# A change to a kernel

A Trainium2 kernel in raw Bass. Each change is traced through the code before it is run; then its result is given, and at the end why.

## The inputs

From the reference program:

~~~python
D_MODEL = 1024
BATCH = 1
SEQ = 512
DEPTH = 1
DEC_BATCH = 8
DEC_SEQ = 1
PAST_LEN = 1024
PAGE_SIZE = 128
D_RNN = D_MODEL
LRU_BLOCKS = 16
LRU_BW = D_RNN // LRU_BLOCKS
CONV_W = 4
LRU_C = 8.0
N_HEADS = 8
HEAD_DIM = 64
N_KV = 2
GROUP = N_HEADS // N_KV
D_Q = N_HEADS * HEAD_DIM
D_KV = N_KV * HEAD_DIM
ROPE_DIM = HEAD_DIM // 4
ROPE_THETA = 500000.0
CMP_LEN = 32
CMP_STRIDE = 16
CMP_HID = 256
SLC_BLOCK = 64
N_SEL = 16
WINDOW = 512
Q_BLOCK = 64
N_EXPERTS = 32
TOP_K = 4
D_FF = D_MODEL
SWIGLU_LIMIT = 7.0
SWIGLU_ALPHA = 1.702
EPS = 1e-6
NEG = -1e30
BIG = 1e30
kernel_name = 'hawk_nsa_moe_step'
~~~

The reference program's inputs, by name, type and shape:

~~~text
x_prompt: float32 [1, 512, 1024]
x_sample: float32 [8, 1, 1024]
page_table: int32 [8, 8]
cache_k_cmp: float32 [1, 80, 128, 2, 64]
cache_v_cmp: float32 [1, 80, 128, 2, 64]
cache_k_slc: float32 [1, 80, 128, 2, 64]
cache_v_slc: float32 [1, 80, 128, 2, 64]
cache_k_win: float32 [1, 8, 512, 2, 64]
cache_v_win: float32 [1, 8, 512, 2, 64]
state_h: float32 [1, 8, 1024]
state_conv: float32 [1, 8, 3, 1024]
g_mix: float32 [1, 1024]
w_in: float32 [1, 1024, 5400]
conv_w: float32 [1, 4, 1024]
conv_b: float32 [1, 1024]
lru_wa: float32 [1, 16, 64, 64]
lru_ba: float32 [1, 16, 64]
lru_wx: float32 [1, 16, 64, 64]
lru_bx: float32 [1, 16, 64]
lru_lambda: float32 [1, 1024]
g_q: float32 [1, 64]
g_k_cmp: float32 [1, 64]
g_k_slc: float32 [1, 64]
g_k_win: float32 [1, 64]
cmp_pos_k: float32 [1, 32, 64]
cmp_w1_k: float32 [1, 32, 64, 256]
cmp_w2_k: float32 [1, 256, 64]
cmp_pos_v: float32 [1, 32, 64]
cmp_w1_v: float32 [1, 32, 64, 256]
cmp_w2_v: float32 [1, 256, 64]
w_proj_a: float32 [1, 1024, 1024]
w_proj_b: float32 [1, 512, 1024]
w_out: float32 [1, 1024, 1024]
g_ffn: float32 [1, 1024]
router_w: float32 [1, 1024, 32]
router_b: float32 [1, 32]
exp_w_up: float32 [1, 32, 1024, 2048]
exp_b_up: float32 [1, 32, 2048]
exp_w_down: float32 [1, 32, 1024, 1024]
exp_b_down: float32 [1, 32, 1024]
~~~

## The kernel

This version passes the check below. Parts that the changes do not touch are left out, as marked.

~~~python
from contextlib import ExitStack
import math
import numpy as np
import concourse.bass as bass
from concourse import mybir
ALU = mybir.AluOpType
ACT = mybir.ActivationFunctionType
AX = mybir.AxisListType.X
F32 = mybir.dt.float32
I32 = mybir.dt.int32
U32 = mybir.dt.uint32
F32R = mybir.dt.float32r
P = 128
D = 1024
KD = D // P
NPR = 512
NSA = 8
NT = NPR + NSA
HN = NT // 2
QT_N = NPR // P
TT = QT_N + 1
PAST = 1024
PAGE = 128
NPG = PAST // PAGE
NPAGES = NSA * NPG
HD = 64
NKV = 2
NG = 4
NH = NKV * NG
NROW = NSA * NH
NHN = NH + 3 * NKV
QC = NH * HD
KVC = 6 * NKV * HD
TC = QC + KVC + 3 * NH
LP = 8
NCH = 32
CHS = PAST // 16
CF = 256
WIN = 512
NE = 32
TOPK = 4
RT = 5
RN = NT // RT
SLOTS = 5 * P
TRASH = NT
SCALE = HD ** -0.5
NEG = -1e30
EPS = 1e-6
LIMIT = 7.0
ALPHA = 1.702
SLOT = 4096
NSLOT = 6
ROUTER_IN = 80
VC = 3 * NKV * HD
class Steps:
    def __init__(self, eng, own):
        self.eng, self.own, self.n, self.last = eng, own, {}, None
    def __call__(self, ins, sem=None):
        sem = self.own if sem is None else sem
        self.n[id(sem)] = self.n.get(id(sem), 0) + 1
        ins.then_inc(sem, 1)
        self.last = (sem, self.n[id(sem)])
    def settle(self):
        self.eng.wait_ge(*self.last)
def ring_plan():
    return [("ar0", 1), ("ag0", 1), ("ar1", 1), ("ag1", 1),
            ("xsk", 2), ("w1k", 1), ("xsv", 2), ("w1v", 1),
            ("kslc", 2), ("vslc", 2), ("kwin", 1), ("vwin", 1),
            ("ga0", 1), ("gb0", 1), ("pa0", 1), ("pb0", 1),
            ("ga1", 1), ("gb1", 1), ("pa1", 1), ("pb1", 1),
            ("wo0", 1), ("wo1", 1)]
def build(nc, d):
    ctx = ExitStack()
    with ctx:
        def sb(name, shape, dt=F32):
            return ctx.enter_context(nc.sbuf_tensor(name, shape, dt))
        def sem(name):
            return ctx.enter_context(nc.semaphore(name))
        def both(name, cols):
            with nc.sbuf_tensor(name, [P, cols], F32) as plain:
                pass
            return plain, ctx.enter_context(nc.sbuf_tensor(name + "_rounded", [P, cols], F32R))
# ... lines 83 to 93 left out
        ident = sb("ident", [P, P])
        SMALL = 1670
        small = sb("small", [P, SMALL])
        bank = ctx.enter_context(nc.psum_tensor("bank", [P, 8, 512], F32))
        at = [0]
        def part(n):
            at[0] += n
            assert at[0] <= SMALL
            return small[:, at[0] - n:at[0]]
# ... lines 103 to 129 left out
        ovf = part(2)
# ... lines 131 to 142 left out
        NFRONT = j
        eslot = [(NFRONT + c) % NSLOT for c in range(6)]
        ebase = [16 * loads[s] for s in eslot]
        def chunk(name, n=1):
            s = slot_of[name]
            return ring[:, s * SLOT:(s + n) * SLOT]
        def w8(name):
            return chunk(name).rearrange("p (k n) -> p k n", k=KD)
# ... lines 151 to 153 left out
        A = slab[:, 0:4 * NT].rearrange("p (m t) -> p m t", m=4)
        V = slab[:, 4 * NT:8 * NT].rearrange("p (m t) -> p m t", m=4)
        IX = slab[:, 8 * NT:12 * NT].rearrange("p (m t) -> p m t", m=4)
        Y = slab[:, 12 * NT:20 * NT].rearrange("p (m t) -> p m t", m=KD)
# ... lines 158 to 163 left out
        PR = slab[:, 0:2048].rearrange("p (b h k) -> p b h k", b=2, h=2)
        PT = slab[:, 2048:4096].rearrange("p (b h k) -> p b h k", b=2, h=2)
# ... lines 166 to 180 left out
        OA = [x.rearrange("p (g v e) -> p g v e", g=NG, v=NKV) for x in (qf[:, 576:1088], slab[:, 5120:5632])]
# ... lines 182 to 185 left out
        mb = slab[:, 5200:5200 + NT]
        sq_rows = oT_st[:, 0:D]
        xm = slab[:, 5120:5120 + 3 * D].rearrange("p (b n) -> p b n", b=3)
        tn = slab[:, 8288:8288 + 2048].rearrange("p (b n) -> p b n", b=2)
        kvf = kvraw[:, :, :].rearrange("p t c -> p (t c)")
        tT = kvf[:, 0:KD * P].rearrange("p (k t) -> p k t", k=KD)
        xr = kvf[:, 1024:1024 + 2048].rearrange("p (b n) -> p b n", b=2)
        lg = kvf[:, 3072:3072 + RT * NE].rearrange("p (t e) -> p t e", t=RT)
        oh = kvf[:, 3232:3232 + 4 * NE].rearrange("p (k e) -> p k e", k=4)
        gd = kvf[:, 3360:3360 + NE]
        gdT = kvf[:, 3392:3392 + P]
        rj = kvf[:, 3520:3520 + 128]
        gffn = qf[:, 0:D]
        bdn = qf[0:NE, D:2 * D]
        rw = oT_st[:, 0:0]
        qtf = qT[:, :, :].rearrange("p g t -> p (g t)")
        rwt = qtf[:, 0:KD * NE].rearrange("p (k e) -> p k e", k=KD)
        rcon = qtf[:, 256:256 + 4 * NE + 128 + 8]
        rbias, iota_e, slot_e, tri = rcon[:, 0:32], rcon[:, 32:64], rcon[:, 64:96], rcon[:, 96:96 + RN]
        tokid = rcon[:, 200:200 + RT].bitcast(I32)
        m4 = qtf[:, 520:520 + RT * NE].rearrange("p (t e) -> p t e", t=RT)
        mx8 = qtf[:, 680:680 + RT * 8].rearrange("p (t k) -> p t k", t=RT)
        ix8 = qtf[:, 720:720 + RT * 8].rearrange("p (t k) -> p t k", t=RT)
        ixf = qtf[:, 760:760 + RT * 4].rearrange("p (t k) -> p t k", t=RT)
        gate = qtf[:, 780:780 + RT * 4].rearrange("p (t k) -> p t k", t=RT)
        rs = qtf[:, 800:832]
        posn = qtf[:, 832:832 + RT * NE].rearrange("p (t e) -> p t e", t=RT)
        dst = qtf[:, 992:992 + RT * 4].rearrange("p (t k) -> p t k", t=RT)
        dsti = qtf[:, 1012:1012 + RT * 4].rearrange("p (t k) -> p t k", t=RT)
        pairs = qtf[:, 1032:1032 + RT * 8].rearrange("p (t k x) -> p t k x", t=RT, k=4)
        ohall = xn[:, 0:2, :].rearrange("p k t -> p (k t)")[:, 0:RT * 4 * NE]\
            .rearrange("p (t k e) -> p t k e", t=RT, k=4)
        bup = oT_st[:, D:D + 512].rearrange("p (e c) -> p e c", e=NE)
        GX = [slab[:, b * D:(b + 1) * D] for b in (0, 1)]
        XT = [slab[:, (2 + b) * D:(3 + b) * D].rearrange("p (k t) -> p k t", k=KD) for b in (0, 1)]
        HH, HL = [slab_r[:, (4 + b) * D:(5 + b) * D].rearrange("p (k t) -> p k t", k=KD) for b in (0, 1)]
        HHf = slab_r[:, 4 * D:5 * D].bitcast(F32)
        YR = [slab[:, (6 + b) * D:(7 + b) * D] for b in (0, 1)]
        AA = [slab[:, 8192 + b * 512:8704 + b * 512] for b in (0, 1)]
        UU = [slab[:, 9216 + b * 512:9728 + b * 512] for b in (0, 1)]
        SG = [wide[:, SLOT + b * 512:SLOT + (b + 1) * 512] for b in (0, 1)]
        bu2 = [wide[:, SLOT + 1024 + b * 16:SLOT + 1040 + b * 16] for b in (0, 1)]
        WH = [xn_r[:, 0:SLOT], wide_r[:, 0:SLOT]]
        WHf = [w.bitcast(F32) for w in WH]
        trow = nc.dram_tensor("token_rows", (NT + P, D), F32).ap()
        table = nc.dram_tensor("slot_table", (NE * SLOTS, 2), I32).ap()
        S = {n: sem(n) for n in """
# ... lines 233 to 240 left out
            ga_done pa_done gb_done pb_done sg_ready m_ready
            wo_done router_in xm_ready ss2 rstd2 t_ready t_turned t_copied lg_done ex_in ex_done gd_ready gd_turned
            gd_copied bd_done y0_ready m4_ready pos_done ent_ready table_in scattered bup_in ovf_ready
            xg_in ent_in x_turned xt_ready ring_used up_read sig_ready h_ready hh_ready hl_ready wh_ready wl_ready y_scaled y_added
            outs_done cache_out""".split()}
        x_rows_in, t_out = ([sem(f"{n}{b}") for b in (0, 1)] for n in ("x_rows_in", "t_out"))
        y0_out = [sem(f"y0_out{b}") for b in range(3)]
        x_in, wtok_in = ([sem(f"{n}{c}") for c in range(4)] for n in ("x_in", "wtok_in"))
        ring_in = [sem(f"ring_in{i}") for i in range(NSLOT)]
# ... lines 250 to 260 left out
        def halves(pair, n=HN):
            return bank[:, 2 * pair:2 * pair + 2, 0:n]
        def expert_slot(c):
            return ring[:, eslot[c] * SLOT:(eslot[c] + 1) * SLOT]
        def expert_slot_low(c):
            return ring_r[:, eslot[c] * SLOT:(eslot[c] + 1) * SLOT]
        def split(x):
            return x.rearrange("p (h t) -> p h t", h=2)
        def fraction(k):
            return P if k < QT_N else NSA
# ... lines 271 to 277 left out
        before = {}
# ... lines 279 to 285 left out
        def some_pages(eng, dst, pool, signal, first, n):
            with eng.Fori(first // 4, (first + n) // 4) as i:
                rows = [eng.value_load(pagetab[0:1, bass.ds(4 * i + u, 1)].bitcast(I32), min_val=0, max_val=d["n_phys"] - 1)
                        for u in range(4)]
                for u, page in enumerate(rows):
                    eng.dma_start(dst[:, bass.ds((4 * i + u) * P, P)], pool[bass.ds(page * P, P), :]).then_inc(signal, 16)
        @block.sync
        def _(sp):
# ... lines 294 to 297 left out
            def slots_free(name):
                for other in dict.fromkeys(before[name]):
                    sp.wait_ge(*frees[other])
            def load(name, src):
                slots_free(name)
                sp.dma_start(chunk(name)[:, 0:src.shape[1]], src).then_inc(ring_in[slot_of[name]], 16)
            def load_pages(name, pool, signal, pages=NPAGES):
                slots_free(name)
                some_pages(sp, chunk(name, 2), pool, signal, 0, pages)
# ... lines 307 to 336 left out
            def expert_chunk(e, c):
                dst = ring[:, eslot[c] * SLOT:(eslot[c] + 1) * SLOT]
                if c < 4:
                    q = order[c]
                    src = d["w_up"][bass.ds(e * D, D), q * 512:(q + 1) * 512].rearrange("(k p) n -> p k n", p=P)
                    dst = dst.rearrange("p (k n) -> p k n", k=KD)
                else:
                    src = d["w_down"][bass.ds(e * D + (c - 4) * 512, 512), :].rearrange("(f p) n -> p f n", p=P)
                    dst = dst.rearrange("p (f n) -> p f n", f=4)
                sp.dma_start(dst, src).then_inc(ring_in[eslot[c]], 16)
# ... lines 347 to 349 left out
            with sp.Fori(1, NE) as e:
                for c in range(6):
                    sp.wait_ge(S["ring_used"], 6 * e + c - 5)
                    expert_chunk(e, c)
            sp.wait_ge(S["ovf_ready"], 1)
            most = sp.value_load(ovf[0:1, 1:2].bitcast(I32), min_val=0, max_val=NT)
            with sp.If(most > P):
# ... lines 357 to 362 left out
        def _(pe):
            mm = pe.matmul
            def two_halves(pair, lhsT, rhs, first, last):
                for h in (0, 1):
                    r = mm(bank[:, 2 * pair + h, 0:HN], lhsT, rhs[:, h * HN:(h + 1) * HN], start=first, stop=last)
                return r
# ... lines 369 to 452 left out
            def hidden_prompt(v):
                w1 = chunk(("w1k", "w1v")[v]).rearrange("p (x l f) -> p x l f", x=2, l=LP)
                pe.wait_ge(S["xp_ready"], v + 1)
                for f in range(2):
                    if v or f:
                        pe.wait_ge(S["ghp_raw"], 2 * v + f)
                    for x in range(2):
                        for l in range(LP):
                            r = mm(bank[:, 6, 66 * x:66 * x + 66], w1[:, x, l, f * P:(f + 1) * P], xp[:, v, l, :],
                                   start=l == 0, stop=l == LP - 1)
                    r.then_inc(S["cp_done"], 1)
# ... lines 464 to 559 left out
            R = slice(0, NROW)
# ... lines 561 to 624 left out
            for m in range(KD):
                c = slice((m % 4) * P, (m % 4 + 1) * P)
                for x, (name, done, ks) in enumerate((("ga", "ga_done", KD), ("pa", "pa_done", KD),
# ... lines 628 to 645 left out
                    if m == 0 and x == 0:
                        pe.wait_ge(S["smp_dve"], 7)
                        pe.transpose(bank[0:HD, 7, 0:NROW], oS[R, :], ident[R, R]).then_inc(S["smp_pe"], 1)
            def out_rows(t):
                if t >= 2:
                    pe.wait_ge(S["xm_ready"], t - 1)
                for h in range(2):
                    w = w8(f"wo{h}")
                    if t == 0:
                        pe.wait_ge(ring_in[slot_of[f"wo{h}"]], count_of[f"wo{h}"])
                    for k in range(KD):
                        r = mm(bank[0:RN, 6 * (t % 2) + h, :], mT[:, k, t * RN:(t + 1) * RN], w[:, k, :],
                               start=k == 0, stop=k == KD - 1)
                r.then_inc(S["wo_done"], 1)
            def places(t):
                pe.wait_ge(S["m4_ready"], t + 1)
                if t == RT - 1:
                    pe.wait_ge(S["ent_ready"], t)
                for u in range(t + 1):
                    lhs = tri if u == t else onesm[:, 0:RN]
                    r = mm(bank[0:RN, 5, P:P + NE], lhs[0:RN, :], m4[0:RN, u, :], start=u == 0, stop=u == t)
                if t == RT - 1:
                    for u in range(RT):
                        r = mm(bank[0:RN, 5, P + NE:P + 2 * NE], onesm[0:RN, 0:RN], m4[0:RN, u, :],
                               start=u == 0, stop=u == RT - 1)
                r.then_inc(S["pos_done"], 1)
            def turn_tile(t):
                pe.wait_ge(S["t_ready"], t + 1)
                if t >= 2:
                    pe.wait_ge(S["y0_ready"], t - 1)
                for k in range(KD):
                    r = pe.transpose(bank[:, 2 + k // 4, (k % 4) * P:(k % 4) * P + RN], tn[0:RN, t % 2, k * P:(k + 1) * P],
                                     ident[0:RN, 0:RN])
                r.then_inc(S["t_turned"], 1)
            def logits(t):
                pe.wait_ge(S["t_copied"], t + 1)
                if t >= 1:
                    pe.wait_ge(S["m4_ready"], t)
                for k in range(KD):
                    r = mm(bank[0:RN, 4, t * NE:(t + 1) * NE], tT[:, k, 0:RN], rwt[:, k, :], start=k == 0, stop=k == KD - 1)
                r.then_inc(S["lg_done"], 1)
            def turn_gates(t):
                pe.wait_ge(S["gd_ready"], t + 1)
                pe.wait_ge(S["ent_ready"], t + 1)
                if t == RT - 1:
                    pe.wait_ge(S["ovf_ready"], 1)
                pe.transpose(bank[0:NE, 5, 0:RN], gd[0:RN, :], ident[0:RN, 0:RN]).then_inc(S["gd_turned"], 1)
            def down_biases(t):
                pe.wait_ge(S["gd_copied"], t + 1)
                if t == RT - 1:
                    pe.wait_ge(S["y0_ready"], t)
                for h in range(2):
                    r = mm(bank[0:RN, 2 + h, :], gdT[0:NE, 0:RN], bdn[:, h * 512:(h + 1) * 512], start=True, stop=True)
                r.then_inc(S["bd_done"], 1)
            pe.wait_ge(S["m_ready"], KD)
            for t in range(RT + 2):
                if t < RT:
                    out_rows(t)
                if t == 1:
                    pe.wait_ge(S["router_in"], ROUTER_IN)
                if t >= 2:
                    places(t - 2)
                if 1 <= t <= RT:
                    turn_tile(t - 1)
                if 2 <= t < RT:
                    turn_gates(t - 2)
                if 1 <= t <= RT:
                    logits(t - 1)
                if t >= RT:
                    turn_gates(t - 2)
                if t >= 2:
                    down_biases(t - 2)
            def turn_rows(n, par):
                pe.wait_ge(S["xg_in"], 16 * n + 16)
                pe.wait_ge(S["xt_ready"], n + 1)
                for k in range(KD):
                    r = pe.transpose(bank[:, 6 + k // 4, (k % 4) * P:(k % 4 + 1) * P], GX[par][:, k * P:(k + 1) * P], ident[:, :])
                r.then_inc(S["x_turned"], 1)
            def block_of(n, par, following):
                for c in range(4):
                    pe.wait_ge(ring_in[eslot[c]], 16 * n + 16 + ebase[c])
                    if c == 0:
                        pe.wait_ge(S["xt_ready"], n + 2)
                    pe.wait_ge(S["up_read"], 4 * n + c + 1)
                    w = ring[:, eslot[c] * SLOT:(eslot[c] + 1) * SLOT].rearrange("p (k n) -> p k n", k=KD)
                    for f in range(4):
                        for k in range(KD):
                            r = mm(bank[:, c, f * P:(f + 1) * P], w[:, k, f * P:(f + 1) * P], XT[par][:, k, :],
                                   start=k == 0, stop=k == KD - 1)
                    r.then_inc(S["ring_used"], 1)
                for c in (4, 5):
                    pe.wait_ge(S["wl_ready"], 2 * n + c - 3)
                    pe.wait_ge(S["hl_ready"], 2 * n + c - 3)
                    if c == 4:
                        pe.wait_ge(S["y_scaled"], n + 1)
                    elif following:
                        turn_rows(n + 1, 1 - par)
                    wl = expert_slot_low(c).rearrange("p (f n) -> p f n", f=4)
                    wh = WH[c - 4].rearrange("p (f n) -> p f n", f=4)
                    for f in range(4):
                        k = 4 * (c - 4) + f
                        for h in range(2):
                            cols = slice(h * 512, (h + 1) * 512)
                            for x, (a, w) in enumerate(((HH, wh), (HH, wl), (HL, wh))):
                                r = mm(bank[:, 4 + h, :], a[:, k, :], w[:, f, cols],
                                       start=k == 0 and x == 0, stop=k == KD - 1 and x == 2)
                    r.then_inc(S["ring_used"], 1)
# ... lines 753 to 759 left out
            block_of(NE - 1, 1, False)
            pe.wait_ge(S["ovf_ready"], 1)
            most = pe.value_load(ovf[0:1, 1:2].bitcast(I32), min_val=0, max_val=NT)
            with pe.If(most > P):
                with pe.Fori(0, NE) as e:
# ... lines 765 to 768 left out
        def _(act):
# ... lines 770 to 780 left out
            def turned_queries(t):
                act.wait_ge(S["qk_turned"], t + 1)
                m = fraction(t)
                fn(qT[:, :, t * P:t * P + m], bank[:, 6, 0:NG * m].rearrange("p (g n) -> p g n", g=NG), ACT.Copy)\
                    .then_inc(S["qk_act"], 1)
            for t in range(TT):
# ... lines 787 to 790 left out
                fn(kvraw[0:m, t, 0:512], bank[0:m, b + 1, :], ACT.Copy)
                fn(kvraw[0:m, t, 512:792], bank[0:m, b + 2, 0:280], ACT.Copy).then_inc(S["tok_copied"], 1)
                act.wait_ge(S["ss_ready"], t + 1)
                fn(rsq[0:m, t, :], ssq[0:m, t, :], ACT.Sqrt, scale=1.0 / HD, bias=eps1[0:m, 0:1]).then_inc(S["rs_root"], 1)
                if t >= 1:
                    turned_queries(t - 1)
            def gates_of(m):
                j = m % 4
                act.wait_ge(S["r_done"], m + 1)
                if m >= 4:
                    act.wait_ge(S["y_ready"], j + 1)
                fn(split(A[:, j, :]), halves(2), ACT.Tanh, scale=0.5, bias=hb[:, 0, m:m + 1]).then_inc(S["th_ready"], 1)
                act.wait_ge(S["i_done"], m + 1)
                fn(split(IX[:, j, :]), halves(3), ACT.Tanh, scale=0.5, bias=hb[:, 1, m:m + 1]).then_inc(S["ti_ready"], 1)
# ... lines 805 to 818 left out
            for m in range(KD):
# ... lines 820 to 823 left out
                fn(xpp[:, m % 2, 3 + HN:3 + NPR], bank[:, 1, 0:NPR - HN], ACT.Copy)
                fn(xps[:, m, :, 3], bank[:, 1, NPR - HN:HN], ACT.Copy).then_inc(S["ar_copied"], 1)
                if m == 0:
                    turned_queries(TT - 1)
# ... lines 828 to 835 left out
            def part_copies(v):
                for u in range(4 * v, 4 * v + 4):
                    act.wait_ge(S["cs_done"], u + 1)
                    if u >= 2:
                        act.wait_ge(S["gh_raw"], u - 1)
                    else:
                        act.wait_ge(S["y_ready"], KD)
                    fn(p1c[:, u % 2, :], bank[:, 2 * (u % 3) + 1, :], ACT.Copy).then_inc(S["p1_copied"], 1)
            def prompt_parts(v):
                for f in range(2):
                    act.wait_ge(S["cp_done"], 2 * v + f + 1)
                    act.wait_ge(S["gh_raw"], 4 * v + 4)
                    if v or f:
                        act.wait_ge(S["ghp_raw"], 2 * v + f)
                    fn(p1c[:, 0, 0:66], bank[:, 6, 66:132], ACT.Copy).then_inc(S["pp_copied"], 1)
            def gelus(v):
                act.wait_ge(S["ghp_raw"], 2 * v + 2)
                for f in range(2):
                    bias = cbias[:, 2 * v + f:2 * v + f + 1]
                    fn(ghp[:, v, f, :], ghp[:, v, f, :], ACT.Gelu_apprx_tanh, bias=bias)
                    x = gh[:, v, f, :, :]
                    fn(x, x, ACT.Gelu_apprx_tanh, bias=bias).then_inc(S["gh_gelu"], 1)
# ... lines 858 to 884 left out
            def turned(i):
                kind, qt, b, g = items[i]
                act.wait_ge(S["att_pa"], i + 1)
                if kind == "out":
                    fn(oT[:, :, qt * P:(qt + 1) * P], bank[:, 4, :].rearrange("p (g t) -> p g t", g=NG), ACT.Copy)\
                        .then_inc(S["att_ta"], 1)
                    return
                if i >= 2:
                    act.wait_ge(S["att_pv"], n_v[i - 2])
                if kind == "cmp":
                    fn(PT[:, i % 2, 0, 0:256], bank[:, 4, 0:256], ACT.Copy).then_inc(S["att_ta"], 1)
                else:
                    n = (qt + 1) * P
                    fn(PT[:, i % 2, :, 0:n], bank[:, 4:6, 0:n], ACT.Copy).then_inc(S["att_ta"], 1)
            act.wait_ge(S["ck_done"], 2)
            fn(ckT[:, :], bank[:, 0, :], ACT.Copy)
            fn(cv[:, :, :], bank[:, 2, :].rearrange("p (t c) -> p t c", t=4), ACT.Copy).then_inc(S["ck_act"], 1)
            act.wait_ge(S["ck_copied"], 2 * NG)
            exponentials(0)
            R = slice(0, NROW)
# ... lines 905 to 917 left out
                else:
                    src, out = bank[R, 5, 1:WIN], sw[R, 1:WIN]
                fn(out, src, ACT.Exp, scale=SCALE, bias=stat[R, 8:9], accum_out=stat[R, 9:10]).then_inc(S["smp_act"], 1)
            for m in range(KD):
                for x, done in ((0, "ga_done"), (1, "gb_done")):
                    act.wait_ge(S[done], m + 1)
                    if m >= 1:
                        act.wait_ge(S["m_ready"], m)
                    fn(split(sg[:, x, :]), halves(2 * x), ACT.Tanh, scale=0.5).then_inc(S["sg_ready"], 1)
            for t in range(RT + 2):
                if 1 <= t <= RT:
                    act.wait_ge(S["t_turned"], t)
                    if t >= 2:
                        act.wait_ge(S["lg_done"], t - 1)
                    fn(tT[:, :, 0:RN], bank[:, 2:4, :].rearrange("p b (k t) -> p (b k) t", k=4)[:, :, 0:RN], ACT.Copy)\
                        .then_inc(S["t_copied"], 1)
                if t >= 2:
                    act.wait_ge(S["gd_turned"], t - 1)
                    if t >= 3:
                        act.wait_ge(S["bd_done"], t - 2)
                    fn(gdT[0:NE, 0:RN], bank[0:NE, 5, 0:RN], ACT.Copy).then_inc(S["gd_copied"], 1)
                if t < RT:
                    act.wait_ge(S["xm_ready"], t + 1)
                    fn(sq_rows[0:RN, :], xm[0:RN, t % 3, :], ACT.Square, accum_out=stat[0:RN, 0:1]).then_inc(S["ss2"], 1)
                    act.wait_ge(S["ss2"], t + 1)
                    fn(stat[0:RN, 1:2], stat[0:RN, 0:1], ACT.Sqrt, scale=1.0 / D, bias=eps1[0:RN, 0:1]).then_inc(S["rstd2"], 1)
                if 1 <= t <= RT:
                    act.wait_ge(S["ex_in"], t)
                    x = ixf[0:RN, t - 1, :]
                    fn(x, x, ACT.Exp, bias=stat[0:RN, 2:3], accum_out=stat[0:RN, 3:4]).then_inc(S["ex_done"], 1)
            act.sem_inc(S["xt_ready"], 1)
            act.sem_inc(S["y_scaled"], 1)
            def turned_rows(n, par):
                act.wait_ge(S["x_turned"], n + 1)
                fn(XT[par][:, :, :], bank[:, 6:8, :].rearrange("p b (k t) -> p (b k) t", k=4), ACT.Copy)\
                    .then_inc(S["xt_ready"], 1)
            def block_of(n, par, following):
                for hf in range(2):
                    act.wait_ge(S["up_read"], 4 * n + 2 * hf + 5)
                    fn(SG[hf], AA[hf], ACT.Sigmoid, scale=ALPHA).then_inc(S["sig_ready"], 1)
                    if hf == 0:
                        act.wait_ge(ring_in[eslot[4]], 16 * n + 16 + ebase[4])
                        fn(WH[0], expert_slot(4), ACT.Copy).then_inc(S["wh_ready"], 1)
                    act.wait_ge(S["h_ready"], 2 * n + hf + 1)
                    fn(HH[:, 4 * hf:4 * hf + 4, :].rearrange("p f t -> p (f t)"), UU[hf], ACT.Copy)\
                        .then_inc(S["hh_ready"], 1)
                    if hf == 0:
                        act.wait_ge(ring_in[eslot[5]], 16 * n + 16 + ebase[5])
                        fn(WH[1], expert_slot(5), ACT.Copy).then_inc(S["wh_ready"], 1)
                if following:
                    turned_rows(n + 1, 1 - par)
                act.wait_ge(S["ring_used"], 6 * n + 6)
                fn(YR[par].rearrange("p (b n) -> p b n", b=2), bank[:, 4:6, :], ACT.Copy, scale=entf[par][:, 1:2])\
                    .then_inc(S["y_scaled"], 1)
            turned_rows(0, 0)
# ... lines 973 to 976 left out
            block_of(NE - 1, 1, False)
            act.wait_ge(S["ovf_ready"], 1)
            most = act.value_load(ovf[0:1, 1:2].bitcast(I32), min_val=0, max_val=NT)
            with act.If(most > P):
                with act.Fori(0, NE) as e:
# ... lines 982 to 985 left out
        def _(dve):
            v = nc.vector
            mine = Steps(dve, S["dve_steps"])
            def one(ins, sem=None):
                mine(ins, sem)
                mine.settle()
            one(v.memset(eps1[:, :], EPS))
            dve.wait_ge(S["small_in"], 16)
            one(v.tensor_scalar(lt[:, 0, :], lruv[:, :, 7], -1.0, None, ALU.mult))
            one(v.tensor_tensor(lt[:, 0, :], lt[:, 0, :], lruv[:, :, 7], ALU.max))
            v.tensor_scalar(negc[:, :, :], cmask[:, :, :], 1.0, -NEG, ALU.subtract, ALU.mult).then_inc(S["lam_ready"], 1)
            dve.wait_ge(S["x_root"], 1)
# ... lines 998 to 1019 left out
            def turned_keys(t):
                dve.wait_ge(S["qk_turned"], t + 1)
                m = fraction(t)
                v.tensor_copy(kT[:, :, t * P:t * P + m], bank[:, 7, 0:3 * m].rearrange("p (b n) -> p b n", b=3))\
                    .then_inc(S["qk_dve"], 1)
# ... lines 1025 to 1066 left out
            def gated_input(m):
                dve.wait_ge(S["ti_ready"], m + 1)
                x = IX[:, m % 4, :]
                one(v.scalar_tensor_tensor(x, x, 1.0, xc[:, m % 2, :], ALU.add, ALU.mult))
# ... lines 1071 to 1102 left out
            def prompt_rows(vv):
                src = kT[:, 0, 0:NPR] if vv == 0 else bank[:, 7, :]
                src = src.rearrange("p (c l two) -> p two l c", c=NCH, l=LP)
                for kv in range(2):
                    for l2 in range(2):
                        mine(v.tensor_copy(xp[l2 * HD:(l2 + 1) * HD, vv, :, kv * NCH:(kv + 1) * NCH],
                                           src[kv * HD:(kv + 1) * HD, l2, :, :]))
                one(v.tensor_copy(xp[:, vv, :, 64:66], posc[:, vv, :, :]), S["xp_ready"])
# ... lines 1111 to 1211 left out
            def sample_queries():
                one(v.memset(qbd[:, :], 0.0))
                one(v.memset(qz[:, :], 0.0))
                for kv in range(NKV):
                    r0 = slice(kv * HD, (kv + 1) * HD)
                    one(v.tensor_copy(qbd[r0, :].rearrange("p (n g v) -> p v g n", n=NSA, g=NG)[:, kv, :, :], qT[r0, :, NPR:NT]))
                for n in range(NSA):
                    one(v.tensor_copy(qz[:, n * (NROW + NH):n * (NROW + NH) + NH], qbd[:, n * NH:(n + 1) * NH]),
                        S["smp_dve"] if n == NSA - 1 else None)
# ... lines 1221 to 1232 left out
            R = slice(0, NROW)
            def sel(x, m, w):
                return x.rearrange("p (a o) -> p a o", o=1).to_broadcast([NROW, m, w])
# ... lines 1236 to 1272 left out
            def branch_turned(b, tiles):
                dve.wait_ge(S["smp_act"], 3 - b)
                w, wn = stat[R, 17 + b:18 + b], stat[R, 19 + b:20 + b]
                one(v.tensor_tensor(w, stat[R, 9:10], stat[R, 12:13], ALU.add))
                one(v.reciprocal(w, w))
                one(v.tensor_tensor(w, w, stat[R, 1 + b:2 + b], ALU.mult))
                one(v.tensor_tensor(wn, w, stat[R, 12:13], ALU.mult))
                dve.wait_ge(S["smp_pe"], 8 - 2 * b)
                one(v.tensor_copy(pt[:, 0:tiles * NROW], bank[:, 6, 0:tiles * NROW]), S["smp_dve"])
            def branch_out(b):
                dve.wait_ge(S["smp_pe"], 9 - 2 * b)
                x = sw2[R, :].rearrange("p (a e) -> p a e", e=HD)
                one(v.tensor_tensor(x.rearrange("p (b a) e -> p b a e", b=2), bank[R, 2 - 2 * b:4 - 2 * b, :].rearrange("p b (a e) -> p b a e", e=HD),
                                    sel16[R, :].rearrange("p (b a o) -> p b a o", b=2, o=1).to_broadcast([NROW, 2, 8, HD]), ALU.mult))
                one(v.tensor_reduce(sw2o[R, :], sw2[R, :].rearrange("p (a e) -> p e a", e=HD), AX, ALU.add))
                one(v.scalar_tensor_tensor(oS[R, :], vn[:, b, :], stat[R, 19 + b:20 + b], oS[R, :], ALU.mult, ALU.add))
                one(v.scalar_tensor_tensor(oS[R, :], sw2o[R, :], stat[R, 17 + b:18 + b], oS[R, :], ALU.mult, ALU.add), S["smp_dve"])
# ... lines 1290 to 1326 left out
            N = slice(0, RN)
            def residual(t):
                dve.wait_ge(S["wo_done"], t + 1)
                dve.wait_ge(x_rows_in[t % 2], 16 * (t // 2 + 1))
                if t >= 3:
                    dve.wait_ge(y0_out[t % 3], 16)
                b = 6 * (t % 2)
                one(v.scalar_tensor_tensor(xm[N, t % 3, :].rearrange("p (h n) -> p h n", h=2), bank[N, b:b + 2, :], 0.5,
                                           xr[N, t % 2, :].rearrange("p (h n) -> p h n", h=2), ALU.mult, ALU.add), S["xm_ready"])
            def normalise(t):
                dve.wait_ge(S["rstd2"], t + 1)
                one(v.reciprocal(stat[N, 4:5], stat[N, 1:2]))
                if t >= 2:
                    dve.wait_ge(t_out[t % 2], 16 * (t // 2))
                    dve.wait_ge(S["t_turned"], t - 1)
                if t == 0:
                    dve.wait_ge(S["router_in"], ROUTER_IN)
                one(v.scalar_tensor_tensor(tn[N, t % 2, :], xm[N, t % 3, :], stat[N, 4:5], gffn[N, :], ALU.mult, ALU.mult),
                    S["t_ready"])
            def choose(t):
                dve.wait_ge(S["lg_done"], t + 1)
                one(v.tensor_tensor(lg[N, t, :], bank[N, 4, t * NE:(t + 1) * NE], rbias[N, :], ALU.add))
                one(v.max(mx8[N, t, :], lg[N, t, :]))
                mine(v.tensor_scalar(stat[N, 2:3], mx8[N, t, 0:1], -1.0, None, ALU.mult))
                one(v.tensor_copy(ixf[N, t, :], mx8[N, t, 0:4]), S["ex_in"])
                one(v.max_index(ix8[N, t, :].bitcast(U32), mx8[N, t, :], lg[N, t, :]))
                one(v.tensor_copy(rs[N, 0:4], ix8[N, t, 0:4].bitcast(U32)))
                for k in range(TOPK):
                    mine(v.tensor_scalar(ohall[N, t, k, :], iota_e[N, :], rs[N, k:k + 1], None, ALU.is_equal))
                mine.settle()
                one(v.tensor_reduce(m4[N, t, :], ohall[N, t, :, :].rearrange("p k e -> p e k"), AX, ALU.add), S["m4_ready"])
                dve.wait_ge(S["ex_done"], t + 1)
                one(v.reciprocal(stat[N, 5:6], stat[N, 3:4]))
                one(v.tensor_scalar(gate[N, t, :], ixf[N, t, :], stat[N, 5:6], None, ALU.mult))
                if t >= 1:
                    dve.wait_ge(S["gd_turned"], t)
                one(v.tensor_scalar(gd[N, :], ohall[N, t, 0, :], gate[N, t, 0:1], None, ALU.mult))
                for k in range(1, TOPK):
                    one(v.scalar_tensor_tensor(gd[N, :], ohall[N, t, k, :], gate[N, t, k:k + 1], gd[N, :], ALU.mult, ALU.add),
                        S["gd_ready"] if k == TOPK - 1 else None)
            def places(t):
                dve.wait_ge(S["pos_done"], t + 1)
                one(v.tensor_tensor(posn[N, t, :], bank[N, 5, P:P + NE], slot_e[N, :], ALU.add))
                x = ohall[N, t, :, :]
                one(v.tensor_tensor(x, x, posn[N, t, :].rearrange("p (o e) -> p o e", o=1).to_broadcast([RN, 4, NE]), ALU.mult))
                mine(v.tensor_copy(pairs[N, t, :, 0].bitcast(I32), tokid[N, t:t + 1].to_broadcast([RN, 4])))
                mine(v.tensor_copy(pairs[N, t, :, 1], gate[N, t, :]))
                one(v.tensor_reduce(dst[N, t, :], x, AX, ALU.add))
                one(v.tensor_copy(dsti[N, t, :].bitcast(I32), dst[N, t, :]), S["ent_ready"])
            def first_rows(t):
                dve.wait_ge(S["bd_done"], t + 1)
                x = xm[N, t % 3, :].rearrange("p (h n) -> p h n", h=2)
                one(v.tensor_tensor(x, x, bank[N, 2:4, :], ALU.add), S["y0_ready"])
            for t in range(RT + 2):
                if t < RT:
                    residual(t)
                if t >= 2:
                    places(t - 2)
                if t == RT + 1:
                    one(v.tensor_reduce(ovf[N, 0:1], bank[N, 5, P + NE:P + 2 * NE], AX, ALU.max))
                    one(v.tensor_copy(ovf[N, 1:2].bitcast(I32), ovf[N, 0:1]), S["ovf_ready"])
                if t < RT:
                    normalise(t)
                if 1 <= t <= RT:
                    choose(t - 1)
                if t >= 2:
                    first_rows(t - 2)
            dve.wait_ge(S["bup_in"], 16)
            dve.sem_inc(S["up_read"], 4)
            def block_of(n, e, par):
                one_bias = bu2[par]
                v.tensor_copy(one_bias, bup[:, bass.ds(e, 1), :].rearrange("p o c -> p (o c)")).then_inc(S["bias_ready"], 1)
                dve.wait_ge(S["bias_ready"], n + 1)
                for hf in range(2):
                    dve.wait_ge(S["ring_used"], 6 * n + 2 * hf + 1)
                    for f in range(4):
                        c = 4 * hf + f
                        r = v.tensor_scalar(AA[hf][:, f * P:(f + 1) * P], bank[:, 2 * hf, f * P:(f + 1) * P],
                                            one_bias[:, c:c + 1], LIMIT, ALU.add, ALU.min)
                    r.then_inc(S["up_read"], 1)
                    dve.wait_ge(S["ring_used"], 6 * n + 2 * hf + 2)
                    for f in range(4):
                        c = KD + 4 * hf + f
                        r = v.tensor_scalar(UU[hf][:, f * P:(f + 1) * P], bank[:, 2 * hf + 1, f * P:(f + 1) * P],
                                            one_bias[:, c:c + 1], LIMIT, ALU.add, ALU.min)
                    r.then_inc(S["up_read"], 1)
                    dve.wait_ge(S["up_read"], 4 * n + 2 * hf + 6)
                    v.tensor_scalar(UU[hf], UU[hf], -LIMIT, 1.0, ALU.max, ALU.add).then_inc(S["u_ready"], 1)
                    dve.wait_ge(S["u_ready"], 2 * n + hf + 1)
                    v.tensor_tensor(UU[hf], UU[hf], AA[hf], ALU.mult).then_inc(S["ua_ready"], 1)
                    dve.wait_ge(S["ua_ready"], 2 * n + hf + 1)
                    dve.wait_ge(S["sig_ready"], 2 * n + hf + 1)
                    v.tensor_tensor(UU[hf], UU[hf], SG[hf], ALU.mult).then_inc(S["h_ready"], 1)
                    dve.wait_ge(S["hh_ready"], 2 * n + hf + 1)
                    half = slice(4 * hf, 4 * hf + 4)
                    v.tensor_tensor(HL[:, half, :].rearrange("p f t -> p (f t)"), UU[hf],
                                    HHf[:, hf * 512:(hf + 1) * 512], ALU.subtract).then_inc(S["hl_ready"], 1)
                    if hf == 0:
                        for c in (4, 5):
                            dve.wait_ge(S["wh_ready"], 2 * n + c - 3)
                            v.tensor_tensor(expert_slot_low(c), expert_slot(c), WHf[c - 4], ALU.subtract).then_inc(S["wl_ready"], 1)
            with dve.Fori(0, NE // 2) as pair:
                block_of(2 * pair, 2 * pair, 0)
                block_of(2 * pair + 1, 2 * pair + 1, 1)
            dve.wait_ge(S["ovf_ready"], 1)
            most = dve.value_load(ovf[0:1, 1:2].bitcast(I32), min_val=0, max_val=NT)
            with dve.If(most > P):
                with dve.Fori(0, NE) as e:
# ... lines 1435 to 1437 left out
        def _(pool):
            dma = pool.dma_start
            dma(ident[:, :], d["ident"]).then_inc(S["ident_in"], 16)
            dma(pagetab[0:1, :].bitcast(I32), d["pages"]).then_inc(S["page_in"], 16)
            dma(gain.rearrange("p h c -> p (h c)"), d["gains"]).then_inc(S["gains_in"], 16)
            pool.wait_ge(S["qk_ready"], TT)
# ... lines 1444 to 1471 left out
            dma(tokid, d["tokid"]).then_inc(S["router_in"], 16)
            def first_rows_out(t):
                pool.wait_ge(S["y0_ready"], t + 1)
                dma(d["y"][t * RN:(t + 1) * RN, :], xm[0:RN, t % 3, :]).then_inc(y0_out[t % 3], 16)
            pool.wait_ge(S["kv_out"], 16 * (TT + 1))
            for t in range(2):
                dma(xr[0:RN, t, :], d["x_rows"][t * RN:(t + 1) * RN, :]).then_inc(x_rows_in[t], 16)
            pool.wait_ge(S["m_ready"], KD)
            dma(bup.rearrange("p e c -> p (e c)"), d["b_up"]).then_inc(S["bup_in"], 16)
            pool.wait_ge(S["table_in"], 48)
            for t in range(RT + 2):
                if t < RT:
                    pool.wait_ge(S["t_ready"], t + 1)
                    dma(trow[t * RN:(t + 1) * RN, :], tn[0:RN, t % 2, :]).then_inc(t_out[t % 2], 16)
                if t + 2 < RT:
                    dma(xr[0:RN, t % 2, :], d["x_rows"][(t + 2) * RN:(t + 3) * RN, :]).then_inc(x_rows_in[t % 2], 16)
                if t >= 2:
                    pool.wait_ge(S["ent_ready"], t - 1)
                    for k in range(TOPK):
                        pool.indirect_dma_start(out=table, out_offset=bass.IndirectOffsetOnAxis(ap=dsti[0:RN, t - 2, k:k + 1].bitcast(U32), axis=0),
                                                in_=pairs[0:RN, t - 2, k, :].bitcast(I32), in_offset=None)\
                            .then_inc(S["scattered"], 16)
                    if t < RT + 1:
                        first_rows_out(t - 2)
            pool.wait_ge(S["scattered"], 16 * RT * TOPK)
            for b in (0, 1):
                pool.wait_ge(t_out[b], 16 * ((RT + 1 - b) // 2))
            def gather(n, par, row):
                dma(ent[par][:, :], table[bass.ds(row, P), :]).then_inc(S["ent_in"], 16)
                pool.wait_ge(S["ent_in"], 16 * n + 16)
                pool.sem_inc(S["pool_steps"], 1)
                pool.indirect_dma_start(out=GX[par][:, :], out_offset=None, in_=trow[:, :],
                                        in_offset=bass.IndirectOffsetOnAxis(ap=ent[par][:, 0:1].bitcast(U32), axis=0))\
                    .then_inc(S["xg_in"], 16)
            def add_rows(n, par):
                pool.wait_ge(S["y_scaled"], n + 2)
                pool.sem_inc(S["pool_steps"], 1)
                pool.indirect_dma_start(out=d["y"][:, :], out_offset=bass.IndirectOffsetOnAxis(ap=ent[par][:, 0:1].bitcast(U32), axis=0),
                                        in_=YR[par], in_offset=None, compute_op=ALU.add).then_inc(S["y_added"], 16)
                pool.wait_ge(S["y_added"], 16 * n + 16)
            gather(0, 0, 0)
            first_rows_out(RT - 1)
            for b in range(3):
                pool.wait_ge(y0_out[b], 16 * ((RT + 2 - b) // 3))
            gather(1, 1, SLOTS)
            with pool.Fori(0, NE // 2 - 1) as pair:
                for b in range(2):
                    add_rows(2 * pair + b, b)
                    gather(2 * pair + (b + 2), b, (2 * pair + (b + 2)) * SLOTS)
            add_rows(NE - 2, 0)
            add_rows(NE - 1, 1)
            pool.wait_ge(S["ovf_ready"], 1)
            most = pool.value_load(ovf[0:1, 1:2].bitcast(I32), min_val=0, max_val=NT)
            with pool.If(most > P):
                with pool.Fori(0, NE) as e:
# ... lines 1527 to 1530 left out
def _constants():
# ... lines 1532 to 1534 left out
    c["causal"] = np.where(k <= q, 0.0, NEG).astype(f)
    c["ident"] = np.eye(P, dtype=f)
    cm = np.zeros((P, QT_N, 32), f)
    for t in range(QT_N):
# ... lines 1539 to 1559 left out
    c["iota16"] = np.tile(np.arange(16, dtype=f), (P, 1))
    n, ch = np.arange(512) // CHS, np.arange(512) % CHS
    c["smask"] = np.where((n[None, :] == rn[:, None]) & (ch < CHS - 1)[None, :], 0.0, NEG).astype(f)
    c["rcon"] = np.concatenate([np.tile(np.arange(NE, dtype=f), (P, 1)), np.tile(np.arange(NE, dtype=f) * SLOTS, (P, 1)),
# ... lines 1564 to 1568 left out
def _layouts(x):
# ... lines 1570 to 1588 left out
    def cols(a):
        k = a.shape[0] // P
        return a.reshape(k, P, 2, 512).transpose(2, 1, 0, 3).reshape(2, P, k * 512)
# ... lines 1592 to 1609 left out
    gains = np.concatenate([np.tile(x["g_q"][0], NH)] + [np.tile(x[n][0], NKV) for n in ("g_k_cmp", "g_k_slc", "g_k_win")])
# ... lines 1611 to 1643 left out
_OUTPUTS = {"y": (NT + P, D), "o_kv": (NT, KVC), "o_kwin": (P, NSA, WIN), "o_vwin": (NSA, WIN, P),
            "o_h": (P, KD, 9), "o_pconv": (P, KD, 3), "o_sconv": (P, KD, NSA, 4)}
def kernel(**inputs):
# ... lines 1647 to 1650 left out
    d = {n: nc.dram_tensor("in_" + n, a.shape, mybir.dt.from_np(a.dtype), kind="ExternalInput").ap() for n, a in arrays.items()}
    d |= {n: nc.dram_tensor("out_" + n, s, F32, kind="ExternalOutput").ap() for n, s in _OUTPUTS.items()}
# ... lines 1653 to 1670 left out
~~~

## The check

Each version is built for the chip and then run in the instruction-level simulator with its race detector on. The run must end, and the outputs must be finite and agree with the reference within bounds. A version can fail by a data race, a semaphore race, a deadlock, NaN or inf, wrong values, a read of memory that it has not written, or a refusal by the build. The simulator fills memory that was never written with NaN and refuses most reads of bytes that still belong to an earlier tile.

## Change 1, to the kernel above

~~~diff
--- before.py
+++ after.py
@@ -687,7 +687,7 @@
             def turn_gates(t):
                 pe.wait_ge(S["gd_ready"], t + 1)
                 pe.wait_ge(S["ent_ready"], t + 1)
-                if t == RT - 1:
+                if t >= RT - 2:
                     pe.wait_ge(S["ovf_ready"], 1)
                 pe.transpose(bank[0:NE, 5, 0:RN], gd[0:RN, :], ident[0:RN, 0:RN]).then_inc(S["gd_turned"], 1)
             def down_biases(t):
@@ -703,7 +703,7 @@
                     out_rows(t)
                 if t == 1:
                     pe.wait_ge(S["router_in"], ROUTER_IN)
-                if t >= 2:
+                if 2 <= t <= RT:
                     places(t - 2)
                 if 1 <= t <= RT:
                     turn_tile(t - 1)
@@ -711,6 +711,8 @@
                     turn_gates(t - 2)
                 if 1 <= t <= RT:
                     logits(t - 1)
+                if t == RT:
+                    places(RT - 1)
                 if t >= RT:
                     turn_gates(t - 2)
                 if t >= 2:
@@ -1380,15 +1382,16 @@
             for t in range(RT + 2):
                 if t < RT:
                     residual(t)
-                if t >= 2:
+                if 2 <= t <= RT:
                     places(t - 2)
-                if t == RT + 1:
-                    one(v.tensor_reduce(ovf[N, 0:1], bank[N, 5, P + NE:P + 2 * NE], AX, ALU.max))
-                    one(v.tensor_copy(ovf[N, 1:2].bitcast(I32), ovf[N, 0:1]), S["ovf_ready"])
                 if t < RT:
                     normalise(t)
                 if 1 <= t <= RT:
                     choose(t - 1)
+                if t == RT:
+                    places(RT - 1)
+                    one(v.tensor_reduce(ovf[N, 0:1], bank[N, 5, P + NE:P + 2 * NE], AX, ALU.max))
+                    one(v.tensor_copy(ovf[N, 1:2].bitcast(I32), ovf[N, 0:1]), S["ovf_ready"])
                 if t >= 2:
                     first_rows(t - 2)
             dve.wait_ge(S["bup_in"], 16)
@@ -1491,7 +1494,7 @@
                         pool.indirect_dma_start(out=table, out_offset=bass.IndirectOffsetOnAxis(ap=dsti[0:RN, t - 2, k:k + 1].bitcast(U32), axis=0),
                                                 in_=pairs[0:RN, t - 2, k, :].bitcast(I32), in_offset=None)\
                             .then_inc(S["scattered"], 16)
-                    if t < RT + 1:
+                    if t < RT:
                         first_rows_out(t - 2)
             pool.wait_ge(S["scattered"], 16 * RT * TOPK)
             for b in (0, 1):
@@ -1510,6 +1513,7 @@
                                         in_=YR[par], in_offset=None, compute_op=ALU.add).then_inc(S["y_added"], 16)
                 pool.wait_ge(S["y_added"], 16 * n + 16)
             gather(0, 0, 0)
+            first_rows_out(RT - 2)
             first_rows_out(RT - 1)
             for b in range(3):
                 pool.wait_ge(y0_out[b], 16 * ((RT + 2 - b) // 3))
~~~

### Trace

1. The hunks, in order.
   - PE `turn_gates`: the `ovf_ready` wait now covers t = 3 and t = 4 (RT = 5). It precedes the transpose into bank 5, columns 0:104.
   - PE main loop: the ordinary `places(t - 2)` call runs only for t = 2..5, so for tiles 0..3.
   - PE main loop: `places(4)` is issued at t = 5, after `logits(4)` and before `turn_gates(3)`. It writes bank 5, columns 128:192.
   - DVE loop: `places` for tiles 0..3 stays. `places(4)` and the two `ovf` instructions move from t = 6 to t = 5, after `choose(4)`.
   - Pool loop: `first_rows_out(t - 2)` now runs for t = 2..4, so for tiles 0..2.
   - Pool, after `gather(0, 0, 0)`: `first_rows_out(3)` is added in front of `first_rows_out(4)`. It touches `xm[.., 0, ..]`, `d["y"]` and `y0_out[0]`.

2. PE order with real numbers.
   - t = 2: `out_rows(2)`, `places(0)`, `turn_tile(1)`, `turn_gates(0)`, `logits(1)`, `down_biases(0)`.
   - t = 4: `out_rows(4)`, `places(2)`, `turn_tile(3)`, `turn_gates(2)`, `logits(3)`, `down_biases(2)`.
   - t = 5: `places(3)`, `turn_tile(4)`, `logits(4)`, `places(4)`, `turn_gates(3)`, `down_biases(3)`.
   - t = 6: `turn_gates(4)`, `down_biases(4)`.
   
   Each tile still gets one `places` and one `turn_gates`.

3. Is bank 5 safe when `places(4)` writes it earlier? DVE reads columns 128:160 for tile 3 in `places(3)`, and PE holds `places(4)` with `pe.wait_ge(S["ent_ready"], t)`, value 4. `ent_ready` reaches 4 on the last instruction of DVE `places(3)`, after the read was settled by `one`. The other reader is ACT, which copies `bank[0:NE, 5, 0:RN]` for tile 2. PE passed `gd_copied` >= 3 in `down_biases(2)` at t = 4, so that read is over. The Trainium skill's PSUM page says two engines on one bank and quadrant at once raise a collision; here these waits separate them. The write itself is ordered.

4. Can PE reach `places(4)`? `logits(4)` waits `t_copied` >= 5 and `m4_ready` >= 4. ACT at t = 5 waits `t_turned` >= 5 and `lg_done` >= 4, then makes the fifth `t_copied`. `turn_tile(4)` needs `t_ready` 5 (`normalise(4)` at DVE t = 4) and `y0_ready` 3 (`first_rows(2)`, also DVE t = 4). `m4_ready` 4 comes from `choose(3)` at DVE t = 4, whose `gd_turned` >= 3 is met by `turn_gates(2)` at PE t = 4. `logits(4)` issues. `places(4)` then needs `m4_ready` 5, which `choose(4)` produces before its later waits. It issues, and `pos_done` reaches 5.

5. PE next enters `turn_gates(3)`. It waits `gd_ready` >= 4, met by `choose(3)`, and `ent_ready` >= 4, met by DVE `places(3)`. The widened test `if t >= RT - 2:` is true for t = 3, so it also waits `pe.wait_ge(S["ovf_ready"], 1)`. Who raises `ovf_ready`? The printed increment is the DVE `tensor_copy` into `ovf[N, 1:2]`, now at DVE t = 5 after `choose(4)` and `places(4)`. So the question is whether `choose(4)` can finish without `turn_gates(3)`.

6. DVE `choose(4)` line by line. `lg_done` >= 5 is met by `logits(4)`. The bias add, maxima, `ex_in` (value 5), one-hot rows and `m4_ready` (value 5) all complete. Then comes `dve.wait_ge(S["ex_done"], t + 1)`, value 5. After it, `if t >= 1: dve.wait_ge(S["gd_turned"], t)` asks for `gd_turned` >= 4.
   
   `gd_turned` is incremented once per `turn_gates`: tiles 0, 1, 2 give 3. The fourth increment is the transpose of `turn_gates(3)`, the instruction PE holds behind `ovf_ready`.

7. Does ACT provide another way around? ACT at t = 5 first makes `t_copied` 5. The next block is `if t >= 2: act.wait_ge(S["gd_turned"], t - 1)`, value 4. Only after that block does it reach `act.wait_ge(S["ex_in"], t)` and the exponential that raises `ex_done` to 5. So ACT also stops on `gd_turned` >= 4, and DVE already stops at `ex_done` >= 5, one line before its own `gd_turned` wait. Two closed cycles exist:
   - PE waits `ovf_ready` 1, held by DVE; DVE waits `ex_done` 5, held by ACT; ACT waits `gd_turned` 4, held by PE.
   - Without ACT, DVE would still wait `gd_turned` 4, held by PE, which waits DVE.

8. Was the wait harmless in the earlier form? There only t = 4 waited for `ovf_ready`. `turn_gates(3)` was free at PE t = 5, so `gd_turned` reached 4, `choose(4)` finished, and DVE t = 6 ran `places(4)` and raised `ovf_ready` before `turn_gates(4)` needed it. The widened condition guards the bank 5 read in DVE `places(4)` against the transpose of tile 3, but that transpose is what frees `gd` for `choose(4)`, which rewrites `gd[N, :]`. The circular need is real.

9. Remaining place, Pool. Tiles 0, 1, 2 leave at t = 2, 3, 4, and `residual(3)` and `residual(4)` need `y0_out[0]` and `y0_out[1]` at 16, given by tiles 0 and 1. Tile 3 now goes out after `gather(0, 0, 0)`; the final waits, 16 × 2, 16 × 2 and 16 × 1, still match tiles {0, 3}, {1, 4} and {2}. No residual after tile 4 reuses `xm`. Counts close, and Pool would only stall at `ent_ready` >= 5 for t = 6.

10. Left-out lines: some semaphore declarations, and parts of the PE, ACT and DVE blocks outside these loops, are not printed. The loops and all three functions in the cycle are printed whole, and each engine is stopped inside its own program, so a later line of those engines cannot release it.

11. Weighing. The bank 5 ordering holds by step 3, and the Pool counts hold by step 9. The cycle of steps 5 to 7 does not depend on timing: with PE at `ovf_ready`, ACT at `gd_turned` and DVE at `ex_done`, none can move. Nothing printed fails before it. The forecast is a deadlock in the router section, at the fourth tile's gate transpose.

Verdict before the run: it deadlocks (chance of passing: 2 in 100).

### Result

The version deadlocked.

~~~text
DeadlockException: Deadlock detected!
simulate(): machine quiescent with 17 timeline(s) still parked — deadlock:
  Core 0: PE waits for DVE, DVE waits for ACT, ACT waits for PE.
  The program has branches, so an instruction said to be still to come may never run.
  Core 0: PE is stuck at I-3157 (Matmult, kernel.py:692): ovf_ready (Sem207) is 0 and must be >= 1. DVE I-7755 (TensorCopy, kernel.py:1394) would add 1, but comes 15 instructions after I-7729, where DVE is stuck.
  Core 0: DVE is stuck at I-7729 (Reciprocal, kernel.py:1361): ex_done (Sem195) is 4 and must be >= 5. ACT I-5576 (Activation, kernel.py:949) would add 1, but comes 2 instructions after I-5573, where ACT is stuck.
  Core 0: ACT is stuck at I-5573 (EventSemaphore, just before kernel.py:940): gd_turned (Sem197) is 3 and must be >= 4. PE I-3157 (Matmult, kernel.py:692) would add 1, but PE is stuck at it; 1 more instruction would add to it.
  Core 0: SP is stuck at I-8796 (FusedRegOps, just before kernel.py:346): ring_used (Sem212) is 0 and must be >= 1. PE I-3232 (Ma
~~~

## Trying a fix

Steps 5 to 7 found it: PE at ovf_ready 0 of 1, DVE at ex_done 4 of 5, ACT at gd_turned 3 of 4. The widened test closes the ring. A second slip: HL shares slab columns 5120:6144 with xm[0], read by tile 3's output issued after gather 0.

~~~diff
--- before.py
+++ after.py
@@ -688,5 +688,5 @@
                 pe.wait_ge(S["gd_ready"], t + 1)
                 pe.wait_ge(S["ent_ready"], t + 1)
-                if t >= RT - 2:
+                if t == RT - 1:
                     pe.wait_ge(S["ovf_ready"], 1)
                 pe.transpose(bank[0:NE, 5, 0:RN], gd[0:RN, :], ident[0:RN, 0:RN]).then_inc(S["gd_turned"], 1)
@@ -1513,6 +1513,7 @@
                                         in_=YR[par], in_offset=None, compute_op=ALU.add).then_inc(S["y_added"], 16)
                 pool.wait_ge(S["y_added"], 16 * n + 16)
+            first_rows_out(RT - 2)
+            pool.wait_ge(y0_out[0], 32)
             gather(0, 0, 0)
-            first_rows_out(RT - 2)
             first_rows_out(RT - 1)
             for b in range(3):
~~~

PE can now make gd_turned 4. ACT copies tile 3's gates before its fifth ex_done, so DVE reads bank 5 for tile 4 only afterwards; ovf_ready still guards tile 4's transpose. Tiles 0 and 3 bring y0_out[0] to 32, before gather 0 can release the block that writes HL. Pool's y0_ready 4 needs nothing later from Pool. The remaining risk is an ordering through left-out lines. Chance of passing: 90 in 100.

The patched version passed the check.

The simulator and its race detector found no deadlock or race in the patched version; the run was not made on a chip. The patch cures the cycle. It gives up the widened `ovf_ready` wait and tile 3's late output. The HL overlap rests on left-out declarations, and no run tested that hunk alone. Holding `gather(0, 0, 0)` for `y0_out[0]` gives up an overlap; a DVE wait before the first `HL` write would also serve.

## Why change 1 failed

A wait must not stand, on its engine, in front of an increment that the wait's own producer needs. The rule comes from the code and the message. Before the change `turn_gates(3)` had no `ovf_ready` wait. It needs none now: DVE reaches the bank 5 reads of `places(4)` only after `choose(4)`, which has waited for that transpose and, through ACT's order, for the copy of its result.

The likely second fault has another rule: bytes that a DMA still reads may be rewritten only by work ordered after that read. Before the change tile 3's output was issued ahead of `gather(0, 0, 0)`. Within one ring a later packet's write comes after an earlier packet's read, so the gather's completion likely covered it, provided that the gather had packets on every engine that carried the output; nothing is ordered across engines. Issued behind the gather, the output had no such cover when block 0 wrote `HL`.

The cycle is made of semaphore waits between independent queues, so a chip would hang too (not run).

The trace in hindsight. The forecast was right. Steps 5 to 7 decided it. One detail of step 7 is false: in `choose(4)` the `ex_done` wait is not one line before the `gd_turned` wait but four, with the reciprocal and the `gate` product between them; the cycle does not depend on it. Step 8 calls the need circular, but the code only makes the wait circular: `places(4)` on DVE already comes after `gd_turned` 4, so the widened guard protected nothing more. Step 9 is incomplete: it cleared later `residual` calls, but did not follow `xm` slot 0 into `HL`, `slab_r` columns 5120:6144, which DVE writes in block 0. That race is likely; the declaration joining `slab` and `slab_r` is left out, and no run showed the race. The patched version issues tile 3's output ahead of `gather(0, 0, 0)` and waits for it. The deadlock itself rests on printed lines.

To carry over. When a semaphore wait is added or moved earlier in one engine's loop, follow its producer back through every wait on the other engines, and check that none needs an increment the waiting engine makes after that wait. When a DMA is issued later, check who next writes the bytes it reads.
